# A change to a kernel

A Trainium2 kernel in raw Bass. Each change is traced through the code before it is run; then its result is given, and at the end why.

## The inputs

From the reference program:

~~~python
D_MODEL = 2048
BATCH = 1
SEQ = 256
DEPTH = 2
DEC_BATCH = 8
DEC_SEQ = 1
PAST_LEN = 256
PAGE_SIZE = 128
N_EVEN = (DEPTH + 1) // 2
N_ODD = DEPTH // 2
BLOCK = 128
SB_HEADS = 8
SB_HEAD_DIM = D_MODEL // 16
SB_W = SB_HEADS * SB_HEAD_DIM
SB_BIAS_INIT = -6.0
RET_HEADS = 8
RET_DK = D_MODEL // 16
RET_DV = 2 * RET_DK
RET_QK_W = RET_HEADS * RET_DK
RET_V_W = RET_HEADS * RET_DV
RET_ROPE_BASE = 10000.0
AB_IN = 3 * SB_W + 2 * RET_QK_W + 2 * RET_V_W
AB_OUT = SB_W + RET_V_W
SSM_EXPAND = 2
SSM_D_INNER = SSM_EXPAND * D_MODEL
SSM_HEAD_DIM = 64
SSM_HEADS = SSM_D_INNER // SSM_HEAD_DIM
SSM_GROUPS = 8
SSM_HPG = SSM_HEADS // SSM_GROUPS
SSM_D_STATE = 128
SSM_CONV = 4
SSM_CONV_DIM = SSM_D_INNER + 2 * SSM_GROUPS * SSM_D_STATE
SSM_IN = SSM_D_INNER + SSM_CONV_DIM + SSM_HEADS
D_FF = 11 * D_MODEL // 4
FFN_CONV = 3
LN_EPS = 1e-5
NORM_EPS = 1e-5
DN_ALPHA = (2 * DEPTH) ** 0.25
DN_BETA = (8 * DEPTH) ** -0.25
~~~

The reference program's inputs, by name, type and shape:

~~~text
x_prompt: float32 [1, 256, 2048]
x_sample: float32 [8, 1, 2048]
cache_k: float32 [1, 20, 128, 8, 128]
cache_v: float32 [1, 20, 128, 8, 128]
page_table: int32 [8, 2]
state_ret: float32 [1, 8, 8, 128, 256]
state_ssm: float32 [1, 8, 64, 64, 128]
state_ssm_conv: float32 [1, 8, 3, 6144]
state_ffn_conv: float32 [2, 8, 2, 11264]
ln1_g: float32 [2, 2048]
ln1_b: float32 [2, 2048]
ln2_g: float32 [2, 2048]
ln2_b: float32 [2, 2048]
w_in_ab: float32 [1, 2048, 9216]
w_out_ab: float32 [1, 3072, 2048]
sb_bias: float32 [1, 8]
w_in_ssd: float32 [1, 2048, 10304]
conv_w_ssd: float32 [1, 4, 6144]
conv_b_ssd: float32 [1, 6144]
dt_bias: float32 [1, 64]
a_log: float32 [1, 64]
d_skip: float32 [1, 64]
norm_w_ssd: float32 [1, 4096]
w_out_ssd: float32 [1, 4096, 2048]
w_up: float32 [2, 2048, 11264]
conv_w_ffn: float32 [2, 3, 11264]
conv_b_ffn: float32 [2, 11264]
w_down: float32 [2, 5632, 2048]
~~~

## The kernel

This version passes the check below. Parts that the changes do not touch are left out, as marked.

~~~python
from contextlib import ExitStack
import math
import numpy as np
import concourse.bass as bass
from concourse import mybir
F32 = mybir.dt.float32
F32R = mybir.dt.float32r
I32 = mybir.dt.int32
ALU = mybir.AluOpType
ACT = mybir.ActivationFunctionType
AX = mybir.AxisListType
P = 128
D = 2048
SEQ = 256
NB = 8
T = SEQ + NB
KT = D // P
H = 8
# ... lines 19 to 25 left out
SSM_IN = 2 * D
XST = SSM_IN // P
G = 8
CT = XST + 2 * G
NH = 64
HD = 64
ALPHA = float((2 * DEPTH) ** 0.25)
EPS = 1e-5
SCALE = float(128 ** -0.5)
GAMMA = [1.0 - 2.0 ** (-5.0 - h) for h in range(H)]
QA, VR, KA, VA, QR, KR = 0, 8, 24, 32, 40, 48
AB_TILES = 56
BM, CM, XS = 0, 8, 16
CK = 4
CN = 4
CW = CK * CN * P
NRAW = 6
# ... lines 43 to 76 left out
        for _ in range(ph.iters):
# ... lines 78 to 88 left out
            last[s] = n
        return out
    return {ph.name: ph for ph in phases}, phases, c, uses, previous(raw), previous(hi)
PHASES, ORDER, CHUNKS, USES, RAW_PREV, HI_PREV = plan()
CONST = {}
def const_layout():
# ... lines 95 to 101 stand in the diff
CONST_W = const_layout()
def constants():
    c = np.zeros((P, CONST_W), np.float32)
    def put(name, a):
        c[:, CONST[name][0]:CONST[name][1]] = a
    j = np.arange(P)
    put("ident", np.eye(P))
    put("ones", np.ones((P, P)))
    put("upper", (j[:, None] >= j[None, :]))
    rot = np.zeros((P, P))
    for m in range(64):
        rot[m + 64, m] = -1.0
        rot[m, m + 64] = 1.0
    put("rot", rot)
# ... lines 116 to 122 stand in the diff
    inv = (np.float32(10000.0) ** (-np.linspace(0.0, 1.0, half, dtype=np.float32))).astype(np.float32)
    pos = np.concatenate([np.arange(SEQ), np.full(NB, PAST)]).astype(np.float32)
    ang = (pos[None, :] * inv[:, None]).astype(np.float32)
    cos, sin = np.cos(ang, dtype=np.float32), np.sin(ang, dtype=np.float32)
    cos, sin = np.concatenate([cos, cos]), np.concatenate([sin, sin])
    put("cosq", cos)
    put("sinq", sin)
    put("cosk", cos * np.float32(SCALE))
    put("sink", sin * np.float32(SCALE))
# ... lines 132 to 136 left out
def param_layout():
    at = 0
    for name, width in (("lng", 4 * KT), ("lnb", 4 * KT), ("sbias", H), ("fcw", DEPTH * 3 * 2 * FT),
                        ("fcb", DEPTH * 2 * FT), ("scw", 4 * CT), ("scb", CT), ("dskip", XST),
                        ("normw", XST), ("dtb", 1), ("alog", 1)):
# ... lines 142 to 144 left out
PARAM_W = param_layout()
OUT_SHAPES = {
    "y": (P, KT, T), "kv": (P, 2 * H, T), "retp": (P, H, 256), "rets": (NB, P, H * 256),
    "ssmp": (P, XST, P), "ssms": (NB, P, SSM_IN),
    "sconv": (P, CT, 11), "sconv_old": (P, CT, 2, NB), "fconv": (DEPTH, P, 2 * FT, 10),
# ... lines 150 to 168 stand in the diff
    def sb(name, shape, dt=F32):
        return ctx.enter_context(nc.sbuf_tensor(name, shape, dt))
    def sem(name):
        return ctx.enter_context(nc.semaphore(name))
    with ctx:
        NHB = 3
        NRB = 5
        with nc.sbuf_tensor("lo", [P, NRAW, CW], F32R) as lo:
            pass
# ... lines 178 to 183 stand in the diff
        pj = sb("pj", [P, AB_TILES * T])
        hi = sb("hi", [P, NHI, CW], F32R)
# ... lines 186 to 191 stand in the diff
        lsum = sb("lsum", [P, T])
        pages_sb = sb("pages", [1, NB * NPG], I32)
        x = x_[:, :].rearrange("p (t n) -> p t n", n=T)
        pt = pj[:, :].rearrange("p (t n) -> p t n", n=T)
        ident, ones = cons[:, 0:P], cons[:, P:2 * P]
        eps_col, one_col = small[:, 0:1], small[:, 1:2]
        def par_of(name):
            return par[:, PARAM[name][0]:PARAM[name][1]]
        lng = par_of("lng").rearrange("p (l t) -> p l t", t=KT)
# ... lines 201 to 205 left out
        def carve(tensor, at, *shape):
            n = int(np.prod(shape))
            v = tensor[:, at:at + n]
            if len(shape) == 2:
                v = v.rearrange("p (a b) -> p a b", a=shape[0])
            elif len(shape) == 3:
                v = v.rearrange("p (a b c) -> p a b c", a=shape[0], b=shape[1])
            return v, at + n
        fst, at = carve(pj, FT * T, 2 * FT, 2, NB)
        fsum, at = carve(pj, at, 2 * FT, NB)
        fnew, at = carve(pj, at, 2 * FT, 10)
        sst, at = carve(pj, CT * T, CT, 3, NB)
        ssum, at = carve(pj, at, CT, NB)
        snew, at = carve(pj, at, CT, 11)
        ftmp = stage[:, :, :].rearrange("p a b -> p (a b)")[:, 0:2 * FT * NB].rearrange("p (a b) -> p a b", b=NB)
        stmp = stage[:, :, :].rearrange("p a b -> p (a b)")[:, 0:CT * NB].rearrange("p (a b) -> p a b", b=NB)
        acc = [ctx.enter_context(nc.psum_tensor(f"acc{n}", [P, 512], F32)) for n in range(4)]
        aux = [ctx.enter_context(nc.psum_tensor(f"aux{n}", [P, 512], F32)) for n in range(4)]
        banks = [aux, acc]
        at = 0
        upper, at = carve(work, at, P)
        rot, at = carve(work, at, P)
        mask, at = carve(work, at, 384)
        cap, at = carve(work, at, 384)
        trig, at = carve(work, at, 4, T)
        decay, at = carve(work, at, H, 384)
        tend, at = carve(work, at, H, 2)
# ... lines 233 to 237 left out
        for _ in range(2):
# ... lines 239 to 244 left out
        for _ in range(2):
# ... lines 246 to 252 left out
        for _ in range(NPB):
            v, at = carve(work, at, H, P)
            page.append(v)
        retp, _ = carve(pj, KA * T, H, 256)
        assert at <= 3 * KT * T, (at, 3 * KT * T)
        at = att0
        s0buf = []
        for _ in range(NRB):
            v, at = carve(work, at, H // 2, 256)
            s0buf.append(v)
        vts, at = carve(work, at, 2048)
        assert at <= 3 * KT * T
        kts, _ = carve(work, c1 - c0 - H * 2 - H * 384, 1024)
        ktm = [carve(work, c1 - c0 - H * 2 - H * 384 + 1024 * (1 + n), 1024)[0] for n in range(2)]
        silg = pt[:, KA:KA + 2 * H, :]
# ... lines 268 to 276 stand in the diff
        wendT, at = carve(work, at, SEQ)
        nctok, at = carve(work, at, 2, NH)
        dtok, at = carve(work, at, 2, NH)
        wend, at = carve(work, at, 2, NH)
        dts, at = carve(work, at, NH)
        cds, at = carve(work, at, NH)
        cdbc, at = carve(work, at, NB, NH)
# ... lines 284 to 289 stand in the diff
        xw0, at = carve(work, at, 2, 512)
        cbm = [cbm0, carve(stage_, 384, 384)[0]]
# ... lines 292 to 298 stand in the diff
            esb.append(v)
        wsb = []
        for _ in range(NW):
            v, at = carve(work, at, 384)
            wsb.append(v)
# ... lines 304 to 313 stand in the diff
            hbuf.append(v)
        assert at <= 3 * KT * T, at
        lsq = pt[:, 0:KT, :]
        lrt = pt[:, KT, :]
        conv_silu0 = {0: 0, "ssd": FT // 2, 1: FT // 2 + CT // CN}
        tap0 = {0: 0, "ssd": 2 * FT, 1: 2 * FT + 2 * CT}
# ... lines 320 to 323 left out
        def row_of(n, rows):
            return ident[0:rows, n:n + 1].to_broadcast([rows, P])
# ... lines 326 to 331 left out
        R = {n: sem(n) for n in SIGNALS}
# ... lines 333 to 335 left out
        def load_chunk(eng, ph, i, j):
# ... lines 337 to 340 left out
            src = d["w"][c] if isinstance(c, int) else d["w"][bass.ds(c, 1)].rearrange("a p f -> (a p) f")
# ... lines 342 to 377 left out
        def split_loop(eng, ph, split, src, evac, first=0, end=None, led=0):
# ... lines 379 to 428 left out
        def _(sp):
# ... lines 430 to 438 left out
        def _(pool):
# ... lines 440 to 490 left out
            def ffn(layer):
                pool.wait_ge(used, PHASES[f"up{layer}"].chunk0)
                if layer == 0:
                    pool.wait_ge(R["kv_out"], 16)
                else:
                    pool.wait_ge(R["sconv_out"], 32)
                pool.dma_start(fst, d["fst"][layer]).then_inc(R["ffn_state_in"], 16)
                up = PHASES[f"up{layer}"]
                pool.wait_ge(drained, 4 * (up.panel0 + up.iters * up.panels) + 4)
                pool.wait_ge(R["ffn_state_in"], 16 * (layer + 1))
                pool.dma_start(d["fconv"][layer], fnew).then_inc(R["ffn_out"], 16)
                pool.dma_start(d["fconv_old"][layer], fst[:, :, 1, :]).then_inc(R["ffn_out"], 16)
            ffn(0)
            pool.wait_ge(R["ffn_out"], 32)
            pool.wait_ge(used, PHASES["dt"].chunk0)
            pool.dma_start(sst, d["sst"]).then_inc(R["sconv_in"], 16)
            pool.wait_ge(R["ln_a"], 2 * (KT // 2))
            pool.wait_ge(R["ln_d"], 2 * (KT // 2))
            pool.dma_start(d["xsave"], x_[:, :]).then_inc(R["x_out"], 16)
            for n in range(8):
                pool.wait_ge(drained, 4 * (PHASES["ssd"].panel0 + 12 + n) + 8)
                pool.wait_ge(R["gate_in"], 16)
                pool.dma_start(d["gate"][:, 4 * n:4 * n + 4, :], stage[:, :, :]).then_inc(R["gate_out"], 16)
            pool.wait_ge(R["sconv_in"], 16)
            pool.dma_start(d["sconv"], snew).then_inc(R["sconv_out"], 16)
            pool.dma_start(d["sconv_old"], sst[:, :, 1:3, :]).then_inc(R["sconv_out"], 16)
# ... lines 517 to 523 stand in the diff
                    pool.wait_ge(R["ss_y"], u - NHB + 1)
                    pool.wait_ge(R[f"ss_out{u % NHB}"], 16 * (u // NHB))
                pool.dma_start(hbuf[u % NHB], d["ssm0"][b][:, half * 2048:half * 2048 + 2048])\
                    .then_inc(R[f"ss_in{u % NHB}"], 16)
            units = 2 * NB
            state_load(0)
# ... lines 530 to 540 stand in the diff
                pool.dma_start(d["ssms"][b][:, half * 2048:half * 2048 + 2048], hbuf[u % NHB])\
# ... lines 542 to 548 stand in the diff
                    pool.wait_ge(R["g_z"], g)
                pool.dma_start(zg, d["gate"][:, 4 * g:4 * g + 4, :]).then_inc(R["z_in"], 16)
                pool.wait_ge(R["g_stc"], g + 1)
                pool.dma_start(d["ssmp"][:, 4 * g:4 * g + 4, :], hst).then_inc(R["g_out"], 16)
            pool.wait_ge(R["g_n"], XST)
            pool.wait_ge(R["g_out"], 16 * G)
            pool.dma_start(x_[:, :], d["xsave"]).then_inc(R["x_back"], 16)
            ffn(1)
            pool.wait_ge(R["ln_a"], 4 * (KT // 2))
            pool.wait_ge(R["ln_d"], 4 * (KT // 2))
            pool.dma_start(d["y"], x_[:, :]).then_inc(R["y_out"], 16)
            pool.wait_ge(R["y_out"], 16)
            pool.wait_ge(R["ffn_out"], 64)
            pool.wait_ge(R["rt_out"], 16)
            pool.wait_ge(R["kv_out"], 16)
        @block.scalar
        def _(act):
            a = act.activation
            def apart(eng):
                eng.wait_ge(R["consts_in"], 48)
            def copy_tiles(eng, ph, i, pb, q):
                for n in range(CN):
# ... lines 571 to 574 left out
                    a(dst, acc[n][:, 0:T], ACT.Copy).then_inc(drained, 1)
# ... lines 576 to 583 left out
            def conv_base(w, bias, dst, silu):
# ... lines 585 to 611 left out
            def sb_values(h):
                bk = banks[h % 2]
# ... lines 614 to 641 left out
            for t in range(H + 1):
                if t < H:
                    h, bk = t, banks[t % 2]
# ... lines 645 to 648 left out
                    for c in range(2):
                        ins = a(ktw[h % 2][:, c, :], bk[1][:, c * P:c * P + P], ACT.Identity,
                                scale=tend[:, h, c:c + 1])
# ... lines 652 to 662 left out
            for q in range(2):
                ins = a(kts[0:NB, q * 512:q * 512 + 512], aux[q][0:NB, :], ACT.Copy)
# ... lines 665 to 699 left out
                    eng.wait_ge(R["ffn_tile"], q + (layer * (FT // 2) + 1))
# ... lines 701 to 703 left out
                act.wait_ge(R["ffn_tile"], (layer + 1) * (FT // 2) + 1)
                split_loop(act, down, split_hi, pt, no_evac)
            act.wait_ge(R["rn_a"], H)
            act.wait_ge(R["sb_ycopy"], H + 1)
# ... lines 708 to 714 left out
            a(dtraw[:, :], acc[0][0:NH, 0:T], ACT.Identity, bias=par_of("dtb")[0:NH, :]).then_inc(drained, 4)
# ... lines 716 to 718 left out
            def xbc_silu(q):
                v = pt[:, q * CN:q * CN + CN, :] if isinstance(q, int) else pt[:, bass.ds(q * CN, CN), :]
                a(v, v, ACT.Silu).then_inc(R["conv_silu"], 1)
            act.wait_ge(R["ssd_sum"], 5)
            split_loop(act, PHASES["ssd"], split_hi, None, conv_base(scw[:, 3, :], scb, xbc_tile, xbc_silu), 0, 6,
                       led=LOOK)
            split_loop(act, PHASES["ssd"], split_hi, None, gate_tiles(4), 6, 10)
            act.wait_ge(R["dt_c"], 1)
            a(dte[0:NH, :], dte[0:NH, :], ACT.Exp).then_inc(R["dt_a"], 1)
            act.wait_ge(R["dt_a"], 1)
            a(dte[0:NH, :], dte[0:NH, :], ACT.Ln, bias=one_col[0:NH, :]).then_inc(R["dt_a"], 1)
            a(acol[0:NH, :], par_of("alog")[0:NH, :], ACT.Exp).then_inc(R["dt_a"], 1)
# ... lines 731 to 754 stand in the diff
            norm(2, True, lead[2])
            ffn(1)
            norm(3, False)
        @block.vector
        def _(dve):
            tt, ts, stt = dve.tensor_tensor, dve.tensor_scalar, dve.scalar_tensor_tensor
            def no_evac(eng, ph, i, pb, q):
                pass
            def residual(l):
                def evac(eng, ph, i, pb, q):
                    for n in range(CN):
# ... lines 766 to 768 left out
                        stt(v, v, ALPHA, acc[n][:, 0:T], ALU.mult, ALU.add).then_inc(drained, 1)
                    for n in range(CN):
                        eng.wait_ge(drained, i.at(4 * ph.panels, 4 * (ph.panel0 + pb) + 4 + n + 1))
                        eng.wait_ge(R["ln_sum"], q * CN + (17 * l + n + 1))
                        t = q * CN + n
                        v = x[:, t, :] if isinstance(t, int) else x[:, bass.ds(t, 1), :].rearrange("p a n -> p (a n)")
                        tt(lsum[:, :], lsum[:, :], v, ALU.add).then_inc(R["ln_sum"], 1)
                return evac
            def clear_sum(l):
                if l:
                    dve.wait_ge(R["ln_var"], l)
                dve.memset(lsum[:, :], 0.0).then_inc(R["ln_sum"], 1)
            def taps(w, sums, new, tap0, conv0, dst, width, after):
                def evac(eng, ph, i, pb, q):
                    for n in range(CN):
# ... lines 784 to 792 left out
                        for k in range(1, width):
                            if k > 1:
                                eng.wait_ge(R["conv_tap"], q * (CN * (width - 2)) + (tap + k - 1))
                            ins = stt(y[:, k:SEQ], h[:, 0:SEQ - k], one(w[:, width - 1 - k, :]), y[:, k:SEQ],
# ... lines 797 to 800 left out
            dve.memset(small[:, 7:8], 1.0).then_inc(R["ffn_tile"], 1)
# ... lines 802 to 816 left out
                tt(tile, tile, cos, ALU.mult).then_inc(R["rot_c"], 1)
                dve.wait_ge(R["rot_m"], m + 1)
                dve.wait_ge(R["rot_c"], m + 1)
                tt(tile, tile, t, ALU.add).then_inc(R["rot_done"], 1)
            dve.wait_ge(R["rot_done"], 2 * H)
            def sb_neg(h, n=384):
                zs, e, _ = temps[h % 2]
# ... lines 824 to 834 left out
            def sb_arg(h, n=384):
                zs, e, _ = (v[:, 0:n] for v in temps[h % 2])
# ... lines 837 to 870 left out
                    dve.tensor_copy(retp[:, h, :], banks[h % 2][0][:, 0:256]).then_inc(R["rt_stc"], 1)
            dve.wait_ge(R["page_used"], 2 * NB * NPG)
            part = temps[1][0][:, 0:NB * H]
            dve.tensor_copy(part, acc[3][:, NB * H:2 * NB * H]).then_inc(R["sb_part"], 1)
# ... lines 875 to 917 left out
                dve.tensor_reduce(lsum[:, :], by_token(lsq), AX.X, ALU.add).then_inc(R["ln_sqsum"], 1)
# ... lines 919 to 944 left out
                    tt(v, stage[:, 0:2, :], stage[:, 2:4, :], ALU.mult).then_inc(R["ffn_tile"], 1)
# ... lines 946 to 948 left out
                dve.wait_ge(R["ffn_tile"], (layer + 1) * (FT // 2) + 1)
# ... lines 950 to 960 left out
            tt(ssum, sst[:, :, 0, :], wb(0), ALU.mult).then_inc(R["ssd_sum"], 1)
            for k in (1, 2):
                tt(stmp, sst[:, :, k, :], wb(k), ALU.mult).then_inc(R["ssd_sum"], 1)
                dve.wait_ge(R["ssd_sum"], 2 * k)
                tt(ssum, ssum, stmp, ALU.add).then_inc(R["ssd_sum"], 1)
                dve.wait_ge(R["ssd_sum"], 2 * k + 1)
# ... lines 967 to 975 left out
            dve.wait_ge(R["x_out"], 16)
            dve.wait_ge(drained, 4 * PHASES["out_ssd"].panel0 + 4)
            r = dtraw[:, :]
            stt(dte[0:NH, :], r, -1.0, r, ALU.mult, ALU.min).then_inc(R["dt_c"], 1)
            dve.wait_ge(R["dt_a"], 3)
            stt(dtT[0:NH, :], r, 0.0, dte[0:NH, :], ALU.max, ALU.add).then_inc(R["dt_c"], 1)
            dve.wait_ge(R["dt_c"], 2)
            ts(dA[0:NH, :], dtT[0:NH, :], acol[0:NH, :], -1.0, ALU.mult, ALU.mult).then_inc(R["dt_c"], 1)
            dve.wait_ge(R["dt_c"], 3)
            dve.tensor_tensor_scan(cumT[0:NH, :], one_col[0:NH, :].to_broadcast([NH, SEQ]), dA[0:NH, 0:SEQ], 0.0,
# ... lines 986 to 991 stand in the diff
            dve.tensor_copy(flat(dtok), aux[0][:, 2 * NH:4 * NH])
            dve.tensor_copy(flat(wend), aux[0][:, 4 * NH:6 * NH])
            dve.tensor_copy(dts[0:NB, :], aux[1][0:NB, 0:NH])
            dve.tensor_copy(cds[0:NB, :], aux[1][0:NB, NH:2 * NH]).then_inc(R["dt_c"], 1)
# ... lines 996 to 1009 stand in the diff
                    stt(v, acc[g % 4][:, :], pt[:, BM + g, SEQ + b:SEQ + b + 1], v, ALU.mult, ALU.add)\
                        .then_inc(R["ss_n"], 1)
            dve.wait_ge(R["ss_y"], 2 * NB)
            xs_s = pt[:, XS:XS + XST, SEQ:T]
            tt(xs_s, xs_s, par_of("dskip").unsqueeze(2).to_broadcast([P, XST, NB]), ALU.mult).then_inc(R["ss_yd"], 1)
# ... lines 1015 to 1069 stand in the diff
            split_loop(dve, PHASES["out_ssd"], split_lo, pt[:, XS:XS + XST, :], residual(2))
            norm(2, True, lead[2])
            ffn(1)
            norm(3, False)
        @block.tensor
        def _(pe):
            mm = pe.matmul
            def turn(out, src):
                k = src.shape[0]
                return pe.transpose(out, src, ident[0:k, 0:k])
            pe.wait_ge(R["consts_in"], 48)
            pe.wait_ge(R["x_lo"], 1)
            products(pe, PHASES["ab"])
            pe.wait_ge(drained, 4 * PHASES["out_ab"].panel0 + 4)
            pe.wait_ge(R["att_in"], 16)
            for m in range(2 * H):
                if m >= 4:
                    pe.wait_ge(R["rot_m"], m - 3)
                mm(aux[m % 4][:, 0:T], rot, pt[:, QR + m, :], start=True, stop=True).then_inc(R["rot_p"], 1)
            def sb_scores(h):
                bk = banks[h % 2]
                k, q = pt[:, KA + h, :], pt[:, QA + h, :]
                if h >= 2:
                    pe.wait_ge(R["sbz_s"], h - 1)
                mm(bk[0][:, 0:256], k[:, 0:P], q[:, 0:SEQ], start=True, stop=True)
                mm(bk[0][:, 256:384], k[:, P:SEQ], q[:, P:SEQ], start=True, stop=True).then_inc(R["sbz"], 1)
            def sb_turn(h):
                bk, v = banks[h % 2], pt[:, VA + h, :]
# ... lines 1098 to 1101 left out
            def sb_sum(h):
                bk, lf = banks[h % 2], temps[h % 2][2]
# ... lines 1104 to 1108 left out
            def sb_out(h):
                bk, w, v = banks[h % 2], temps[h % 2][1], vtok[h % 2][:, 0, :]
# ... lines 1111 to 1147 left out
            def ret_scores(h):
                bk = banks[h % 2]
# ... lines 1150 to 1160 left out
            def ret_out(h):
                bk, w, v, k = banks[h % 2], temps[h % 2][2], vtok[h % 2], ktw[h % 2]
# ... lines 1163 to 1246 left out
            pe.wait_ge(R["x_lo"], 3)
# ... lines 1248 to 1258 left out
            pe.wait_ge(R["dt_c"], 5)
# ... lines 1260 to 1263 left out
            turn(aux[1][0:NB, 0:NH], dtT[0:NH, SEQ:T])
            turn(aux[1][0:NB, NH:2 * NH], cdT[0:NH, :]).then_inc(R["sm_t"], 1)
            pe.wait_ge(R["dt_c"], 7)
            for b in range(NB):
                m = mm(aux[2][:, b * NH:b * NH + NH], row_of(b, NB), cds[0:NB, :], start=True, stop=True)
            m.then_inc(R["cd_p"], 1)
            for q in range(G):
                if q >= 4:
                    pe.wait_ge(R["ss_x"], q - 3)
# ... lines 1273 to 1284 stand in the diff
                u = 2 * b + g // 4
                pe.wait_ge(R["ss_n"], n + 1)
                for t in range(4):
                    c = (4 * g + t) * NB + b
                    o = (g % 4) * 512 + t * P
                    m = mm(aux[3][:, c:c + 1], hbuf[u % NHB][:, o:o + P], pt[:, CM + g, SEQ + b:SEQ + b + 1],
                           start=True, stop=True)
                if g % 4 == 3:
                    m.then_inc(R["ss_y"], 1)
            for n in range(NB * G + 3):
                if n < NB * G:
                    spread(n)
# ... lines 1297 to 1352 stand in the diff
            products(pe, PHASES["up1"])
            products(pe, PHASES["down1"])
            norm(3)
def feature_major(a, axis=-1):
    a = np.moveaxis(np.asarray(a), axis, 0)
# ... lines 1358 to 1362 left out
def kernel(**inputs):
# ... lines 1364 to 1389 left out
    def put(name, a, rows=P):
        param[0:rows, PARAM[name][0]:PARAM[name][1]] = a.reshape(rows, -1)
# ... lines 1392 to 1423 left out
    d["gate"] = nc.dram_tensor("gate", (P, XST, T), F32, kind="Internal").ap()
# ... lines 1425 to 1453 left out
    return tuple(np.ascontiguousarray(a) for a in out)
~~~

## The check

Each version is built for the chip and then run in the instruction-level simulator with its race detector on. The run must end, and the outputs must be finite and agree with the reference within bounds. A version can fail by a data race, a semaphore race, a deadlock, NaN or inf, wrong values, a read of memory that it has not written, or a refusal by the build. The simulator fills memory that was never written with NaN and refuses most reads of bytes that still belong to an earlier tile.

## Change 1, to the kernel above

~~~diff
--- before.py
+++ after.py
@@ -95,7 +95,7 @@
     at = 0
     for name, width in (("ident", P), ("ones", P), ("upper", P), ("rot", P), ("mask", 384), ("cap", 384),
                         ("cosq", T), ("sinq", T), ("cosk", T), ("sink", T), ("decay", H * 384),
-                        ("tend", 2 * H), ("mask2", 384), ("pick", 15)):
+                        ("tend", 2 * H), ("sel", 2 * P + NH + NB), ("pick", 15)):
         CONST[name] = (at, at + width)
         at += width
     return at
@@ -116,7 +116,10 @@
     key = np.concatenate([np.tile(j[:, None], (1, 256)), np.tile(j[:, None] + 128, (1, 128))], 1)
     query = np.concatenate([np.arange(256), np.arange(128, 256)])[None, :]
     put("mask", key < query)
-    put("mask2", key <= query)
+    part = np.where(j[:, None] <= j[None, :], 0.0, -1e30)
+    by_head = j[:, None] % NH == np.arange(NH)[None, :]
+    by_sample = (j[:, None] < 64) & (j[:, None] % 32 == np.arange(NB)[None, :])
+    put("sel", np.concatenate([part, np.eye(P), by_head, by_sample], 1))
     put("pick", np.tile(np.arange(15) == 7, (P, 1)))
     put("cap", np.where(key < query, 0.0, -1e30))
     half = 64
@@ -150,19 +153,20 @@
     "fconv_old": (DEPTH, P, 2 * FT, NB),
 }
 SIGNALS = (
-    "att_in", "cd_p", "cd_ready", "consts_in", "conv_base", "conv_silu", "conv_tap", "dt_a", "dt_c", "ffn_out",
-    "ffn_state_in", "ffn_sum", "ffn_tile", "g_arg", "g_bc", "g_bt", "g_btc", "g_cb", "g_cbm", "g_e", "g_inv",
-    "g_n", "g_out", "g_sq", "g_sqrt", "g_ss", "g_ssc", "g_st", "g_stc", "g_w", "g_x", "g_xt", "g_yd", "g_yh",
-    "g_z", "gate_in", "gate_out", "kv_out", "ln_a", "ln_cen", "ln_d", "ln_mean", "ln_norm", "ln_rstd", "ln_sq",
-    "ln_sqrt", "ln_sqsum", "ln_sum", "ln_var", "mask_in", "page_in0", "page_in1", "page_in2", "page_used",
-    "pages_in", "rn_a", "rn_b", "rn_bc", "rn_inv", "rn_sq", "rn_sqrt", "rn_sum", "rot_c", "rot_done", "rot_m",
-    "rot_p", "rs_in0", "rs_in1", "rs_in2", "rs_in3", "rs_in4", "rs_km", "rs_new", "rs_o", "rs_out0", "rs_out1",
-    "rs_out2", "rs_out3", "rs_out4", "rs_t", "rs_tc", "rs_y", "rs_yc", "rt_k", "rt_out", "rt_p", "rt_s",
-    "rt_st", "rt_stc", "rt_t", "rt_v", "rt_y", "rt_yc", "sb_L", "sb_arg", "sb_cap", "sb_e", "sb_incl", "sb_lf",
-    "sb_m", "sb_na", "sb_part", "sb_vs", "sb_vt", "sb_w", "sb_y", "sb_ycopy", "sbz", "sbz_s", "sconv_in",
-    "sconv_out", "sm_t", "small_set", "ss_h", "ss_in0", "ss_in1", "ss_in2", "ss_n", "ss_o", "ss_out0",
-    "ss_out1", "ss_out2", "ss_t", "ss_x", "ss_y", "ss_ya", "ss_yd", "ssd_sum", "x_back", "x_hi", "x_in",
-    "x_lo", "x_out", "y_out", "z_in",
+    "att_in", "cd_p", "cd_ready", "consts_in", "conv_base", "conv_silu", "conv_tap", "cum_hi", "cum_lo",
+    "dt_a", "dt_c", "ffn_out", "ffn_state_in", "ffn_sum", "ffn_tile", "g_bc", "g_bt", "g_btc", "g_cb", "g_cbm",
+    "g_e", "g_inv", "g_n", "g_out", "g_rb", "g_sq", "g_sqrt", "g_ss", "g_st", "g_stc", "g_w", "g_x", "g_xt",
+    "g_yd", "g_yh", "g_z", "gate_in", "gate_out", "kv_out", "ln_a", "ln_cen", "ln_d", "ln_mean", "ln_norm",
+    "ln_rstd", "ln_sq", "ln_sqrt", "ln_sqsum", "ln_sum", "ln_var", "page_in0", "page_in1", "page_in2",
+    "page_used", "pages_in", "rn_a", "rn_b", "rn_bc", "rn_inv", "rn_sq", "rn_sqrt", "rn_sum", "rot_c",
+    "rot_done", "rot_m", "rot_p", "rs_in0", "rs_in1", "rs_in2", "rs_in3", "rs_in4", "rs_km", "rs_new", "rs_o",
+    "rs_out0", "rs_out1", "rs_out2", "rs_out3", "rs_out4", "rs_t", "rs_tc", "rs_y", "rs_yc", "rt_k", "rt_out",
+    "rt_p", "rt_s", "rt_st", "rt_stc", "rt_t", "rt_v", "rt_y", "rt_yc", "samples_out", "sb_L", "sb_arg",
+    "sb_cap", "sb_e", "sb_incl", "sb_lf", "sb_m", "sb_na", "sb_part", "sb_vs", "sb_vt", "sb_w", "sb_y",
+    "sb_ycopy", "sbz", "sbz_s", "sconv_in", "sconv_out", "sel_in", "sel_r", "sm_t", "small_set", "ss_h",
+    "ss_in0", "ss_in1", "ss_in2", "ss_n", "ss_o", "ss_out0", "ss_out1", "ss_out2", "ss_t", "ss_x", "ss_xh",
+    "ss_xl", "ss_y", "ss_ya", "ss_yd", "ssd_sum", "x_back", "x_hi", "x_in", "x_lo", "x_out", "xd_zero",
+    "y_out", "z_in",
 )
 def build(nc, d):
     ctx = ExitStack()
@@ -178,6 +182,8 @@
         raw = sb("raw", [P, NRAW, CW])
         with nc.sbuf_tensor("work", [P, 3 * KT * T], F32) as work:
             pass
+        with nc.sbuf_tensor("workr", [P, 3 * KT * T], F32R) as workr:
+            pass
         x_ = sb("x", [P, KT * T])
         xh = sb("xh", [P, KT, T], F32R)
         xl = sb("xl", [P, KT, T], F32R)
@@ -186,6 +192,8 @@
         cons = sb("cons", [P, 2 * P])
         pick = sb("pick", [P, 15])
         par = sb("par", [P, PARAM_W])
+        with nc.sbuf_tensor("selr", [P, 2 * P + NH + NB], F32R) as selr:
+            pass
         stage = sb("stage", [P, CN, T])
         small = sb("small", [P, 8])
         dtraw = sb("dtraw", [NH, T])
@@ -268,9 +276,9 @@
         rinv, at = carve(work, KT * T, T)
         rsq, at = carve(work, at, 2, 2, T)
         at = 0
-        smask = stage[:, :, :].rearrange("p a b -> p (a b)")[:, 0:384]
         cumT, at = carve(work, at, SEQ)
         dtT, at = carve(work, at, T)
+        cumr, _ = carve(workr, at, SEQ)
         dte, at = carve(work, at, T)
         cdT, at = carve(work, at, NB)
         dA, at = carve(work, at, T)
@@ -284,6 +292,9 @@
         acol, at = carve(work, at, 1)
         ssm0 = at
         stage_ = stage[:, :, :].rearrange("p a b -> p (a b)")
+        sel = stage_[:, 0:2 * P + NH + NB]
+        block_cap, identr = selr[:, 0:P], selr[:, P:2 * P]
+        by_head, by_sample = selr[:, 2 * P:2 * P + NH], selr[:, 2 * P + NH:2 * P + NH + NB]
         cbm0, at = carve(work, at, 384)
         btok0, at = carve(work, at, 2, P)
         xdt0, at = carve(work, at, 2, 512)
@@ -292,7 +303,7 @@
         btok = [btok0, carve(stage_, 768, 2, P)[0]]
         xdt = [xdt0, carve(pj, CT * T, 2, 512)[0]]
         xw = [xw0, carve(pj, CT * T + 1024, 2, 512)[0]]
-        NE, NW = 2, 2
+        NE, NW = 4, 3
         esb = []
         for _ in range(NE):
             v, at = carve(work, at, 384)
@@ -304,10 +315,11 @@
         hst, at = carve(work, at, 4, P)
         zg, at = carve(work, at, 4, T)
         gsq, at = carve(work, at, 4, T)
-        gsum, at = carve(work, at, G, T)
+        ginv, at = carve(work, at, T)
         assert at <= 3 * KT * T, at
         at = ssm0
-        xds, at = carve(work, at, SSM_IN)
+        xdr, at = carve(workr, at, SSM_IN)
+        xtmp = [carve(pj, CT * T + 512 * n, 512)[0] for n in range(2)]
         hbuf = []
         for _ in range(NHB):
             v, at = carve(work, at, SSM_IN // 2)
@@ -517,7 +529,8 @@
             pool.wait_ge(used, PHASES["out_ssd"].chunk0)
             pool.wait_ge(R["x_out"], 16)
             pool.wait_ge(R["gate_out"], 16 * 12)
-            pool.dma_start(smask, d["const"][:, CONST["mask2"][0]:CONST["mask2"][1]]).then_inc(R["mask_in"], 16)
+            pool.dma_start(sel, d["const"][:, CONST["sel"][0]:CONST["sel"][1]]).then_inc(R["sel_in"], 16)
+            pool.memset(xdr[0:32, :].bitcast(F32), 0.0).then_inc(R["xd_zero"], 1)
             def state_load(u):
                 b, half = u // 2, u % 2
                 if u >= NHB:
@@ -530,11 +543,6 @@
             state_load(1)
             for u in range(units):
                 b, half = u // 2, u % 2
-                pool.wait_ge(R[f"ss_in{u % NHB}"], 16 * (u // NHB + 1))
-                pool.wait_ge(R["cd_ready"], 1)
-                hv = hbuf[u % NHB].rearrange("p (h q) -> p h q", q=HD)
-                f = cdbc[:, b, 32 * half:32 * half + 32].unsqueeze(2).to_broadcast([P, 32, HD])
-                pool.tensor_tensor(hv, hv, f, ALU.mult).then_inc(R["ss_h"], 1)
                 if u + 2 < units:
                     state_load(u + 2)
                 pool.wait_ge(R["ss_n"], 4 * (u + 1))
@@ -542,7 +550,8 @@
                     .then_inc(R[f"ss_out{u % NHB}"], 16)
             for s in range(NHB):
                 pool.wait_ge(R[f"ss_out{s}"], 16 * ((units - s + NHB - 1) // NHB))
-            pool.wait_ge(R["ss_ya"], 1)
+            pool.wait_ge(R["ss_y"], 2 * NB)
+            pool.memset(small[0:1, 7:8], 1.0).then_inc(R["samples_out"], 1)
             pool.wait_ge(R["gate_out"], 16 * 12)
             for g in range(G):
                 if g >= 1:
@@ -731,24 +740,57 @@
             act.wait_ge(R["dt_c"], 4)
             a(wendT[0:NH, :], cumT[0:NH, :], ACT.Exp, bias=cumT[0:NH, SEQ - 1:SEQ], scale=-1.0).then_inc(R["dt_a"], 1)
             a(cdT[0:NH, :], dA[0:NH, SEQ:T], ACT.Exp).then_inc(R["dt_a"], 1)
+            a(cumr[0:NH, :], cumT[0:NH, :], ACT.Copy).then_inc(R["cum_hi"], 1)
+            act.wait_ge(R["sel_in"], 16)
+            a(selr[:, :], sel, ACT.Copy).then_inc(R["sel_r"], 1)
+            for q in range(G):
+                act.wait_ge(R["ss_x"], q + 1)
+                if q == 0:
+                    act.wait_ge(R["xd_zero"], 1)
+                a(xdr[0:NB, q * 512:q * 512 + 512], xtmp[q % 2][0:NB, :], ACT.Copy).then_inc(R["ss_xh"], 1)
+            def group_bc(g):
+                act.wait_ge(R["g_bt"], g + 1)
+                if g >= 2:
+                    act.wait_ge(R["g_st"], g - 1)
+                a(btok[g % 2], acc[0][:, 0:256].rearrange("p (c s) -> p c s", c=2), ACT.Copy).then_inc(R["g_btc"], 1)
+                act.wait_ge(R["g_cb"], g + 1)
+                if g >= 2:
+                    act.wait_ge(R["g_w"], 8 * (g - 1))
+                a(cbm[g % 2], aux[0][:, 0:384], ACT.Copy).then_inc(R["g_cbm"], 1)
             def head_decay(n):
-                act.wait_ge(R["g_arg"], n + 1)
-                a(esb[n % 2], esb[n % 2], ACT.Exp).then_inc(R["g_e"], 1)
-            for g in range(G):
-                act.wait_ge(R["g_bt"], g + 1)
-                if g == 0:
-                    act.wait_ge(R["z_in"], 16)
-                a(btok[0], aux[1][:, 0:256].rearrange("p (c s) -> p c s", c=2), ACT.Copy).then_inc(R["g_btc"], 1)
-                for k in range(8):
-                    head_decay(8 * g + k)
+                bk, e = acc[1 + n % 3], esb[n % NE]
+                act.wait_ge(R["g_bc"], n + 1)
+                if n >= NE:
+                    act.wait_ge(R["g_w"], n - NE + 1)
+                a(e[:, 0:256], bk[:, 0:256], ACT.Exp, bias=nctok[:, 0, n:n + 1])
+                a(e[:, 256:384], bk[:, 256:384], ACT.Exp, bias=nctok[:, 1, n:n + 1]).then_inc(R["g_e"], 1)
+            def group_squares(g):
+                act.wait_ge(R["g_z"], g + 1)
+                if g >= 1:
+                    act.wait_ge(R["g_ss"], g)
+                a(gsq, pt[:, XS + 4 * g:XS + 4 * g + 4, :], ACT.Square).then_inc(R["g_sq"], 1)
+            def group_state(g):
                 act.wait_ge(R["g_st"], g + 1)
                 if g >= 1:
                     act.wait_ge(R["g_out"], 16 * g)
                 a(hst, aux[0][:, :].rearrange("p (t s) -> p t s", t=4), ACT.Copy).then_inc(R["g_stc"], 1)
-                act.wait_ge(R["g_z"], g + 1)
-                a(gsq, pt[:, XS + 4 * g:XS + 4 * g + 4, :], ACT.Square).then_inc(R["g_sq"], 1)
-            act.wait_ge(R["g_ssc"], G)
-            a(gsum, gsum, ACT.Sqrt).then_inc(R["g_sqrt"], 1)
+            act.wait_ge(R["samples_out"], 1)
+            act.wait_ge(R["ss_ya"], 1)
+            group_bc(0)
+            for g in range(G):
+                for k in range(8):
+                    head_decay(8 * g + k)
+                    if k == 3 and g >= 1:
+                        group_squares(g - 1)
+                    if k == 4 and g >= 1:
+                        group_state(g - 1)
+                    if k == 5 and g + 1 < G:
+                        group_bc(g + 1)
+            group_state(G - 1)
+            group_squares(G - 1)
+            act.wait_ge(R["g_ss"], G)
+            a(ginv[0:G, :], aux[1][0:G, 0:T], ACT.Sqrt, bias=eps_col[0:G, :], scale=1.0 / 512)\
+                .then_inc(R["g_sqrt"], 1)
             act.wait_ge(R["g_n"], XST)
             act.wait_ge(R["g_out"], 16 * G)
             split_loop(act, PHASES["out_ssd"], split_hi, pt[:, XS:XS + XST, :], no_evac)
@@ -986,6 +1028,8 @@
                                    ALU.mult, ALU.add).then_inc(R["dt_c"], 1)
             dve.wait_ge(R["dt_a"], 5)
             tt(wendT[0:NH, :], wendT[0:NH, :], dtT[0:NH, 0:SEQ], ALU.mult).then_inc(R["dt_c"], 1)
+            dve.wait_ge(R["cum_hi"], 1)
+            tt(cumr[NH:2 * NH, :], cumT[0:NH, :], cumr[0:NH, :].bitcast(F32), ALU.subtract).then_inc(R["cum_lo"], 1)
             dve.wait_ge(R["sm_t"], 1)
             flat = (lambda v: v.rearrange("p c h -> p (c h)"))
             ts(flat(nctok), aux[0][:, 0:2 * NH], -1.0, None, ALU.mult).then_inc(R["dt_c"], 1)
@@ -996,14 +1040,35 @@
             dve.wait_ge(R["cd_p"], 1)
             dve.tensor_copy(cdbc.rearrange("p b h -> p (b h)"), aux[2][:, :]).then_inc(R["cd_ready"], 1)
             dve.wait_ge(R["dt_c"], 7)
-            for q in range(G):
-                dve.wait_ge(R["ss_t"], q + 1)
-                tt(xds[0:NB, q * 512:q * 512 + 512].rearrange("p (h e) -> p h e", e=HD),
-                   dts[0:NB, 8 * q:8 * q + 8].unsqueeze(2).to_broadcast([NB, 8, HD]),
-                   acc[q % 4][0:NB, :].rearrange("p (h e) -> p h e", e=HD), ALU.mult).then_inc(R["ss_x"], 1)
+            dve.wait_ge(R["sconv_out"], 32)
+            dve.wait_ge(R["xd_zero"], 1)
+            def low_part(q):
+                dve.wait_ge(R["ss_xh"], q + 1)
+                o = slice(q * 512, q * 512 + 512)
+                tt(xdr[32:32 + NB, o], xtmp[q % 2][0:NB, :], xdr[0:NB, o].bitcast(F32), ALU.subtract)\
+                    .then_inc(R["ss_xl"], 1)
+            for q in range(G + 1):
+                if q < G:
+                    dve.wait_ge(R["ss_t"], q + 1)
+                    if q >= 2:
+                        dve.wait_ge(R["ss_xl"], q - 1)
+                    tt(xtmp[q % 2][0:NB, :].rearrange("p (h e) -> p h e", e=HD),
+                       dts[0:NB, 8 * q:8 * q + 8].unsqueeze(2).to_broadcast([NB, 8, HD]),
+                       acc[q % 4][0:NB, :].rearrange("p (h e) -> p h e", e=HD), ALU.mult).then_inc(R["ss_x"], 1)
+                if q >= 1:
+                    low_part(q - 1)
+            def decay_state(u):
+                b, half = u // 2, u % 2
+                dve.wait_ge(R[f"ss_in{u % NHB}"], 16 * (u // NHB + 1))
+                hv = hbuf[u % NHB].rearrange("p (h q) -> p h q", q=HD)
+                f = cdbc[:, b, 32 * half:32 * half + 32].unsqueeze(2).to_broadcast([P, 32, HD])
+                tt(hv, hv, f, ALU.mult).then_inc(R["ss_h"], 1)
+            dve.wait_ge(R["cd_ready"], 1)
             for b in range(NB):
                 for g in range(G):
                     u = 2 * b + g // 4
+                    if g % 4 == 0:
+                        decay_state(u)
                     dve.wait_ge(R["ss_o"], G * b + g + 1)
                     dve.wait_ge(R["ss_h"], u + 1)
                     v = hbuf[u % NHB][:, (g % 4) * 512:(g % 4) * 512 + 512]
@@ -1015,55 +1080,54 @@
             dve.wait_ge(R["ss_yd"], 1)
             tt(xs_s, xs_s, aux[3][:, 0:XST * NB].rearrange("p (t b) -> p t b", b=NB), ALU.add).then_inc(R["ss_ya"], 1)
             dskip, normw = par_of("dskip"), par_of("normw")
-            dve.wait_ge(R["mask_in"], 16)
-            dve.wait_ge(R["z_in"], 16)
+            dve.wait_ge(R["samples_out"], 1)
+            def inputs(g, c):
+                dve.wait_ge(R["g_xt"], 2 * g + c + 1)
+                if g >= 2:
+                    dve.wait_ge(R["g_yh"], 8 * (g - 1))
+                    dve.wait_ge(R["g_st"], g - 1)
+                src = acc[0][:, :].rearrange("p (h e) -> p h e", e=HD)
+                for o, f in ((xdt[g % 2], dtok), (xw[g % 2], wend)):
+                    ins = tt(o[:, c, :].rearrange("p (h e) -> p h e", e=HD),
+                             f[:, c, 8 * g:8 * g + 8].unsqueeze(2).to_broadcast([P, 8, HD]), src, ALU.mult)
+                ins.then_inc(R["g_x"], 1)
+            def weights(n):
+                dve.wait_ge(R["g_e"], n + 1)
+                dve.wait_ge(R["g_cbm"], n // 8 + 1)
+                if n >= NW:
+                    dve.wait_ge(R["g_yh"], n - NW + 1)
+                tt(wsb[n % NW], esb[n % NE], cbm[(n // 8) % 2], ALU.mult).then_inc(R["g_w"], 1)
             def pair_out(n):
                 dve.wait_ge(R["g_yh"], 2 * n + 2)
                 v = pt[:, XS + n, 0:SEQ]
                 stt(v, v, dskip[:, n:n + 1], aux[2 + n % 2][:, 0:SEQ], ALU.mult, ALU.add).then_inc(R["g_yd"], 1)
-            def exponent(n):
-                dve.wait_ge(R["g_bc"], n // 2 + 1)
-                if n >= 2:
-                    dve.wait_ge(R["g_w"], n - 1)
-                bk, o, e = acc[2 + (n // 2) % 2], (n % 2) * 256, esb[n % 2]
-                ts(e[:, 0:256], bk[:, o:o + 256], nctok[:, 0, n:n + 1], 0.0, ALU.add, ALU.min)
-                ts(e[:, 256:384], bk[:, o + 128:o + 256], nctok[:, 1, n:n + 1], 0.0, ALU.add, ALU.min)\
-                    .then_inc(R["g_arg"], 1)
-            for g in range(G):
-                dve.wait_ge(R["g_cb"], g + 1)
-                tt(cbm[0], smask, aux[0][:, 0:384], ALU.mult).then_inc(R["g_cbm"], 1)
-                for c in range(2):
-                    dve.wait_ge(R["g_xt"], 2 * g + c + 1)
-                    src = acc[c][:, :].rearrange("p (h e) -> p h e", e=HD)
-                    for o, f in ((xdt[0], dtok), (xw[0], wend)):
-                        ins = tt(o[:, c, :].rearrange("p (h e) -> p h e", e=HD),
-                                 f[:, c, 8 * g:8 * g + 8].unsqueeze(2).to_broadcast([P, 8, HD]), src, ALU.mult)
-                ins.then_inc(R["g_x"], 1)
-                dve.wait_ge(R["g_cbm"], g + 1)
-                exponent(8 * g)
-                for k in range(8):
-                    n = 8 * g + k
-                    if k < 7:
-                        exponent(n + 1)
-                    dve.wait_ge(R["g_e"], n + 1)
-                    if n >= 2:
-                        dve.wait_ge(R["g_yh"], n - 1)
-                    tt(wsb[n % 2], esb[n % 2], cbm[0], ALU.mult).then_inc(R["g_w"], 1)
-                    if k % 2 == 1 and k >= 3:
-                        pair_out(n // 2 - 1)
-                pair_out(4 * g + 3)
+            def gate(g):
                 dve.wait_ge(R["z_in"], 16 * (g + 1))
                 dve.wait_ge(R["g_yd"], 4 * g + 4)
                 v = pt[:, XS + 4 * g:XS + 4 * g + 4, :]
                 tt(v, v, zg, ALU.mult).then_inc(R["g_z"], 1)
-                dve.wait_ge(R["g_ss"], g + 1)
-                ts(gsum[:, g, :], aux[1][:, 0:T], 1.0 / 512, EPS, ALU.mult, ALU.add).then_inc(R["g_ssc"], 1)
+            inputs(0, 0)
+            inputs(0, 1)
+            for g in range(G):
+                for k in range(8):
+                    n = 8 * g + k
+                    weights(n)
+                    if k % 2 and n >= 3:
+                        pair_out(n // 2 - 1)
+                    if k == 1 and g >= 1:
+                        gate(g - 1)
+                    if k == 6 and g + 1 < G:
+                        inputs(g + 1, 0)
+                    if k == 7 and g + 1 < G:
+                        inputs(g + 1, 1)
+            pair_out(4 * G - 1)
+            gate(G - 1)
             dve.wait_ge(R["g_sqrt"], 1)
-            dve.reciprocal(gsum, gsum).then_inc(R["g_inv"], 1)
-            dve.wait_ge(R["g_inv"], 1)
+            dve.reciprocal(ginv[0:G, :], ginv[0:G, :]).then_inc(R["g_inv"], 1)
             for t in range(XST):
+                dve.wait_ge(R["g_rb"], t // 4 + 1)
                 v = pt[:, XS + t, :]
-                stt(v, v, normw[:, t:t + 1], gsum[:, t // 4, :], ALU.mult, ALU.mult).then_inc(R["g_n"], 1)
+                stt(v, v, normw[:, t:t + 1], acc[(t // 4) % 4][:, 0:T], ALU.mult, ALU.mult).then_inc(R["g_n"], 1)
             dve.wait_ge(R["g_n"], XST)
             dve.wait_ge(R["x_back"], 32)
             clear_sum(2)
@@ -1273,12 +1337,14 @@
                 for t in range(4):
                     m = turn(acc[q % 4][0:NB, t * P:t * P + P], pt[:, XS + 4 * q + t, SEQ:T])
                 m.then_inc(R["ss_t"], 1)
-            pe.wait_ge(R["ss_x"], G)
+            pe.wait_ge(R["ss_xl"], G)
+            pe.wait_ge(R["sel_r"], 1)
             def spread(n):
                 b, g = n // G, n % G
                 if n >= 4:
                     pe.wait_ge(R["ss_n"], n - 3)
-                mm(acc[g % 4][:, :], row_of(b, NB), xds[0:NB, g * 512:g * 512 + 512], start=True, stop=True)\
+                mm(acc[g % 4][:, :], by_sample[0:40, b:b + 1].to_broadcast([40, P]),
+                   xdr[0:40, g * 512:g * 512 + 512], start=True, stop=True)\
                     .then_inc(R["ss_o"], 1)
             def read_state(n):
                 b, g = n // G, n % G
@@ -1297,56 +1363,92 @@
                 if n >= 3:
                     read_state(n - 3)
             pe.wait_ge(R["ss_ya"], 1)
-            for g in range(G):
+            pe.wait_ge(R["cum_lo"], 1)
+            def group_cb(g):
                 bm, cm = pt[:, BM + g, :], pt[:, CM + g, :]
-                if g >= 1:
-                    pe.wait_ge(R["g_stc"], g)
+                if g == 1:
+                    pe.wait_ge(R["g_cbm"], 1)
+                if g >= 2:
+                    pe.wait_ge(R["g_stc"], g - 1)
                 mm(aux[0][:, 0:256], bm[:, 0:P], cm[:, 0:SEQ], start=True, stop=True)
                 mm(aux[0][:, 256:384], bm[:, P:SEQ], cm[:, P:SEQ], start=True, stop=True).then_inc(R["g_cb"], 1)
+            def group_b(g):
                 if g >= 1:
-                    pe.wait_ge(R["g_ssc"], g)
+                    pe.wait_ge(R["g_x"], 2 * g)
                 for c in range(2):
-                    m = turn(aux[1][:, c * P:c * P + P], bm[:, c * P:c * P + P])
+                    m = turn(acc[0][:, c * P:c * P + P], pt[:, BM + g, c * P:c * P + P])
                 m.then_inc(R["g_bt"], 1)
-                for c in range(2):
-                    for t in range(4):
-                        m = turn(acc[c][:, t * P:t * P + P], pt[:, XS + 4 * g + t, c * P:c * P + P])
-                    m.then_inc(R["g_xt"], 1)
-                def decays(q):
-                    n = 4 * g + q
-                    if n >= 2:
-                        pe.wait_ge(R["g_arg"], 2 * (n - 1))
-                    for k in range(2):
-                        m = mm(acc[2 + n % 2][:, k * 256:k * 256 + 256], row_of(2 * n + k, NH), cumT[0:NH, :],
-                               start=True, stop=True)
-                    m.then_inc(R["g_bc"], 1)
-                decays(0)
-                for q in range(4):
-                    if q < 3:
-                        decays(q + 1)
-                    n = 4 * g + q
-                    if n >= 2:
-                        pe.wait_ge(R["g_yd"], n - 1)
-                    if q == 0:
-                        pe.wait_ge(R["g_x"], g + 1)
-                    for k in range(2):
-                        h = 2 * n + k
-                        pe.wait_ge(R["g_w"], h + 1)
-                        o = (2 * q + k) * HD
-                        y = aux[2 + n % 2][k * HD:k * HD + HD, :]
-                        mm(y[:, 0:SEQ], xdt[0][:, 0, o:o + HD], wsb[h % 2][:, 0:SEQ], start=True, stop=False)
-                        m = mm(y[:, P:SEQ], xdt[0][:, 1, o:o + HD], wsb[h % 2][:, 256:384], start=False, stop=True)
-                        m.then_inc(R["g_yh"], 1)
+            def group_x(g, c):
                 pe.wait_ge(R["g_btc"], g + 1)
+                if c:
+                    pe.wait_ge(R["g_x"], 2 * g + 1)
+                for t in range(4):
+                    m = turn(acc[0][:, t * P:t * P + P], pt[:, XS + 4 * g + t, c * P:c * P + P])
+                m.then_inc(R["g_xt"], 1)
+            def decays(n):
+                bk, s = acc[1 + n % 3], by_head[:, n:n + 1].to_broadcast([P, P])
+                if n >= 3:
+                    pe.wait_ge(R["g_e"], n - 2)
+                mm(bk[:, 0:256], s, cumr[:, :], start=True, stop=False)
+                mm(bk[:, 0:P], identr, block_cap, start=False, stop=True)
+                mm(bk[:, 256:384], s, cumr[:, P:SEQ], start=True, stop=False)
+                mm(bk[:, 256:384], identr, block_cap, start=False, stop=True).then_inc(R["g_bc"], 1)
+            def head_out(n):
+                g, p, k = n // 8, n // 2, n % 2
+                if p >= 2 and k == 0:
+                    pe.wait_ge(R["g_yd"], p - 1)
+                if n % 8 == 0:
+                    pe.wait_ge(R["g_x"], 2 * g + 2)
+                pe.wait_ge(R["g_w"], n + 1)
+                o, w = (n % 8) * HD, wsb[n % NW]
+                y = aux[2 + p % 2][k * HD:k * HD + HD, :]
+                mm(y[:, 0:SEQ], xdt[g % 2][:, 0, o:o + HD], w[:, 0:SEQ], start=True, stop=False)
+                mm(y[:, P:SEQ], xdt[g % 2][:, 1, o:o + HD], w[:, 256:384], start=False, stop=True)\
+                    .then_inc(R["g_yh"], 1)
+            def group_state(g):
+                pe.wait_ge(R["g_cbm"], min(g + 2, G))
                 for t in range(4):
                     o = slice(t * P, t * P + P)
-                    mm(aux[0][:, o], xw[0][:, 0, o], btok[0][:, 0, :], start=True, stop=False)
-                    m = mm(aux[0][:, o], xw[0][:, 1, o], btok[0][:, 1, :], start=False, stop=True)
+                    mm(aux[0][:, o], xw[g % 2][:, 0, o], btok[g % 2][:, 0, :], start=True, stop=False)
+                    m = mm(aux[0][:, o], xw[g % 2][:, 1, o], btok[g % 2][:, 1, :], start=False, stop=True)
                 m.then_inc(R["g_st"], 1)
+            def group_sum(g):
                 pe.wait_ge(R["g_sq"], g + 1)
                 for t in range(4):
-                    m = mm(aux[1][:, 0:T], ones, gsq[:, t, :], start=t == 0, stop=t == 3)
+                    m = mm(aux[1][0:G, 0:T], pick[:, 7 - g:15 - g], gsq[:, t, :],
+                           start=g == 0 and t == 0, stop=g == G - 1 and t == 3)
                 m.then_inc(R["g_ss"], 1)
+            group_b(0)
+            group_cb(0)
+            group_x(0, 0)
+            group_x(0, 1)
+            for n in range(3):
+                decays(n)
+            for g in range(G):
+                for k in range(8):
+                    n = 8 * g + k
+                    if n + 3 < NH:
+                        decays(n + 3)
+                    head_out(n)
+                    if k == 1 and g >= 1:
+                        group_state(g - 1)
+                    if k == 2 and g + 1 < G:
+                        group_b(g + 1)
+                        group_cb(g + 1)
+                    if k == 3 and g >= 1:
+                        group_sum(g - 1)
+                    if k == 3 and g + 1 < G:
+                        group_x(g + 1, 0)
+                    if k == 5 and g + 1 < G:
+                        group_x(g + 1, 1)
+            pe.wait_ge(R["g_stc"], G - 1)
+            group_state(G - 1)
+            group_sum(G - 1)
+            pe.wait_ge(R["g_inv"], 1)
+            for g in range(G):
+                if g >= 4:
+                    pe.wait_ge(R["g_n"], 4 * (g - 3))
+                mm(acc[g % 4][:, 0:T], row_of(g, G), ginv[0:G, :], start=True, stop=True).then_inc(R["g_rb"], 1)
             products(pe, PHASES["out_ssd"])
             norm(2)
             pe.wait_ge(R["x_lo"], 4)
~~~

### Trace

1. Hunks in order.
- Constants: `mask2` (384) becomes `sel` (2·128+64+8 = 328); values `part`, identity, `by_head`, `by_sample`.
- `SIGNALS`: nine names added (`cum_hi`, `cum_lo`, `g_rb`, `samples_out`, `sel_in`, `sel_r`, `ss_xh`, `ss_xl`, `xd_zero`); `g_arg`, `g_ssc`, `mask_in` removed.
- Allocation: `workr` aliases `work`; `selr` aliases the head of `stage`; `cumr` lies over `dte`.
- Carving: `NE, NW = 4, 3`; `ginv` replaces `gsum`; `xdr` replaces `xds`; `xtmp` in `pj`.
- Pool: `sel` DMA, memset of `xdr`, state decay removed, `samples_out` added.
- ACT: `cumr`, `selr` and `xdr` copies; exponent with bias read from PSUM; `group_bc`, `group_state`, `group_squares`.
- DVE: low parts, `decay_state`, a new group pipeline, normalisation from `acc`.
- PE: f32r `spread`, `decays` with a cap, double buffering, sums in `aux[1][0:8]`, `g_rb` broadcasts.

2. Space. The scratch columns before `ssm0` printed here sum to about 2337. The group layout adds cbm 384, btok 256, xdt and xw 2048, esb 1536, wsb 1152, hst 512, zg 1056, gsq 1056, ginv 264, so about 10601 of 12672. The sample layout keeps the old sizes, 4096 + 3·2048. `xtmp` ends at 12672+1024 in a `pj` of 14784. `selr` ends at column 328, and `cbm[1]` starts at 384 of `stage`.

3. Does each aliased view reach the intended bytes? `work` and then `workr` are allocated and freed before `x_`, so both start there. `selr` is freed before `stage`. `a(selr[:, :], sel, ACT.Copy)` therefore rounds in place, element onto itself, after `sel_in` 16.

4. `cumr` over `dte`: the last `dte` read is the `stt` into `dtT`, which raises `dt_c` to 2. ACT has waited `dt_c` 4 before writing rows 0..63. DVE writes rows 64..127 after `cum_hi`, both its inputs starting at partition 0, so no cross-quadrant input pair arises. The old `x` there was saved, and DVE waits `x_out`.

5. Contraction of `spread`: 40 rows. Rows 0..31 are zeroed by Pool (`xd_zero`), rows 0..7 then overwritten by ACT after that wait, rows 32..39 by `low_part`. `by_sample` column b is one at rows b and 32+b only. No NaN row is left. The memset goes through `bitcast(F32)` on an f32r tensor; the Trainium skill does not say whether the build wants a rounding producer there, so a small refusal risk stays open.

6. May the memset hit live bytes? It covers part of `x` and of `xh`. Pool has waited `used` ≥ out_ssd's `chunk0`, `x_out` 16 and `gate_out`, so the split operands are consumed and x is stored.

7. `xtmp` loop. q=0 writes slot 0; q=1 writes slot 1, then `low_part(0)` after `ss_xh` 1; q=2 waits `ss_xl` 1, which also means that ACT has read slot 0; q=8 runs `low_part(7)` only. The slots lie over `sst`, and DVE waits `sconv_out` 32. PE waits `ss_xl` 8, so all hi and low parts are there.

8. The removed Pool multiply took waits on `ss_in` and `cd_ready` with it. `decay_state(u)` carries the first and a DVE wait the second; `ss_h` u+1 stands before the update. Pool at u=1 loads unit 3 after `ss_y` 1 and `ss_out0` 16. That `ss_y` needs `read_state(3)`, which needs `ss_n` 4 from unit 0, already loaded. No cycle there; at the end Pool waits all outputs and `ss_y` 16, then raises `samples_out`.

9. Can group buffers overwrite sample buffers? ACT and DVE both wait `samples_out` before writing work. `ss_y` 16 comes from the last PE matmul of the samples, and the skill's TensorE page says matmuls complete in program order, so the `xdr` reads are over. `ss_ya` frees `aux[3]` for PE.

10. Decay values. `by_head` picks rows n and 64+n, giving hi+lo = cum of the query. Columns 0:128 and 256:384 get the cap; columns 128:256 need none. The third matmul's start clears bits over the whole bank, but the first group is already complete and its data stay, as the PSUM page says. The block cap is 0 for key ≤ query, else −1e30, whose exponential is 0. With `nctok` holding −cum of the key, allowed exponents are at most about 0. This matches `mask2`.

11. Bank reuse in `decays`: n=3 goes to acc[1] after `g_e` 1; n=40 goes to acc[2] after `g_e` 38, the reader of head 37. `esb[n%4]` waits `g_w` n−3 and `wsb[n%3]` waits `g_yh` n−2. These are the exact last users.

12. acc[0] sequence: transposed B, ACT copies (`g_btc`), x half 0, DVE (`g_x` 2g+1), x half 1, DVE (`g_x` 2g+2), next B after `g_x` 2(g+1). `inputs` raises `g_x` once per half, so the counts fit.

13. aux[0] sequence: cb(0), cb(1) after `g_cbm` 1, state(0) after `g_cbm` 2, cb(2) after `g_stc` 1, state(1) after `g_cbm` 3. At the end, state(7) waits `g_stc` 7 and `g_cbm` 8. Each write follows the preceding reader.

14. Deadlock at g=1. PE n=10 issues decays(13), head 10, then cb(2) waits `g_stc` 1. ACT copies the state after head_decay(12), whose decays came at PE n=9; it needs `g_w` 9, and before it group_squares(0) needs `g_z` 1. DVE gate(0) follows weights(9) and pair_out(3), needing `g_yh` 8. All are behind PE's position, so it proceeds. At PE k=5, group_x(2,1) waits `g_x` 5, from DVE after weights(14): that needs `g_e` 15 (decays(14) issued at n=11) and `g_yh` 12. Heads through 13 are issued.

15. group_bc(g+1) on ACT after k=5 needs `g_bt` g+2 from PE k=2; PE k=3 waits for `g_btc`, and head_decay(8g+5) has its decays from k=2 and needs `g_w` 8g+2. That holds. The z chain: Pool loads z(1) after `g_stc` 1 and `g_z` 1, and gate(1) comes at g=2. The last trip, gate(7), needs Pool's seventh load after `g_stc` 7 and `g_z` 7, both available.

16. Double buffers: inputs(2,·) waits `g_yh` 8 and `g_st` 1, the users of xdt[0] and xw[0]. btok waits `g_st`, cbm waits `g_w` 8(g−1). gsq waits `g_ss`, hst waits `g_out`.

17. Norm sums: `pick[:, 7 - g:15 - g]` puts the one at column g; the only start is g=0, t=0, and no other matmul touches aux[1] meanwhile. The 32 matmuls accumulate into rows 0..7. Square root uses scale 1/512 and the eps bias, the same formula as before. `row_of(g, G)` spreads row g; acc[g%4] at g=4 waits `g_n` 4. `stt` reads one PSUM tensor. out_ssd's ACT and DVE splits come after `g_n` 32; the inner waits of `products` are left out.

18. Weighing: no race, cycle or wrong index appears. The riskiest access is the f32r matmul over `xdr[0:40]`, closed by the `xd_zero` wait on ACT and `ss_xl` on PE; the residual doubt is a builder rule on f32r producers or the zero-step f32r stationary operand. The forecast is a pass.

Verdict before the run: it passes the check (chance of passing: 83 in 100).

### Result

The version passed the check.

## Why change 1 passed

A near version failed with a data race:

~~~text
RaceCondition: Single-core race (core 0)
WRITE(work) without proper synchronization with prior op READ(work) which is PE instruction #15893, but this WRITE is only synchronized with PE instructions through #15878. The current op is SDMA packets on SWDGE queue 0 (qPoolDynamic) engines 0,1,2,3,4,5,6,7,8,9,10,11,12,13,14,15 (#125 on engine 0).
Prior Instruction I-11615 :  PE Matmult out=[dt.float32@aux3_set+247:[[512, 128], [1, 1]]] in=[dt.float32@pj_set+4223:[[14784, 128], [1, 1]], dt.float32@work_set+8225:[[12672, 128], [1, 128]]] start_tensor_calc=True stop_tensor_calc=True tile_size=(128, 128) tile_position=(0, 0) 
[cut]
~~~

From that version to this one:

~~~diff
--- before.py
+++ after.py
@@ -551,4 +551,5 @@
             for s in range(NHB):
                 pool.wait_ge(R[f"ss_out{s}"], 16 * ((units - s + NHB - 1) // NHB))
+            pool.wait_ge(R["ss_y"], 2 * NB)
             pool.memset(small[0:1, 7:8], 1.0).then_inc(R["samples_out"], 1)
             pool.wait_ge(R["gate_out"], 16 * 12)
@@ -1390,6 +1391,6 @@
                     pe.wait_ge(R["g_e"], n - 2)
                 mm(bk[:, 0:256], s, cumr[:, :], start=True, stop=False)
+                mm(bk[:, 0:P], identr, block_cap, start=False, stop=True)
                 mm(bk[:, 256:384], s, cumr[:, P:SEQ], start=True, stop=False)
-                mm(bk[:, 0:P], identr, block_cap, start=False, stop=True)
                 mm(bk[:, 256:384], identr, block_cap, start=False, stop=True).then_inc(R["g_bc"], 1)
             def head_out(n):
~~~

The tightest spot is the handover of `work` from the sample phase to the group phase. By the printed carving, `zg` starts at 2337 + 5888 = 8225, inside `hbuf[0]` (6433 to 8481). The near message names a PE read at `work_set+8225`, writing `aux3_set+247`. Column 247 is `(4 * g + t) * NB + b` for g=7, t=2, b=7: the last sample's `read_state(63)`. The writer is a SWDGE DMA on Pool's queue, very likely the first load of `zg`.

In the near version Pool had waited for `ss_y` 13 before its last state load, and after that only on `ss_n` and the `ss_out` semaphores, besides a `gate_out` count already reached. Those cover the DVE updates and the outgoing DMAs, not PE's last reads. The earlier kernel was protected by `pool.wait_ge(R["ss_ya"], 1)`, since DVE raises `ss_ya` after `ss_y` 16. Now `pool.wait_ge(R["ss_y"], 2 * NB)` does it: the sixteenth increment sits on the last matmul, and the TensorE page has matmuls complete in program order. `samples_out` passes this on to ACT and DVE.

The second hunk matters too. By the PSUM page, the start at 256:384 clears the whole bank's bits, so a cap issued after it would overwrite columns 0:128 instead of adding. The passing order puts the cap first. The near run stopped at the race, so that fault was not run.

On a chip. No chip run of this version is shown, and a pass in the simulator leaves that open.

The trace in hindsight. The forecast was right. Steps 8 and 9 decided it: Pool waits `ss_y` 16 before `samples_out`, and that count comes from the last PE matmul. Step 9 named only ACT and DVE as writers, while the message shows Pool's own DMA. Step 10 gave the cap order its rule.
Step 15 is false in "Pool's seventh load": gate(7) waits `z_in` 128, the eighth load; its waits `g_stc` 7 and `g_z` 7 are right. The pass settles the builder doubts of steps 5 and 18 on the f32r memset and the zero-step operand, for this build only. Step 17 left `products` open, its lines being left out.

To carry over. When a phase change replaces a wait that implied PE had finished reading, check that the queue whose DMA first overwrites those bytes still waits on PE's last matmul, not just on the writers and output DMAs. With several PSUM groups in one bank and 32-partition quadrant, finish each group's accumulation before the next start there.
